# A change to a kernel

A Trainium2 kernel in Tile. Each change is traced through the code before it is run; then its result is given, and at the end why.

## The inputs

From the reference program:

~~~python
D_MODEL = 1024
BATCH = 1
SEQ = 256
DEPTH = 2
GRID_W = 64
CTX_LEN = 256
D_CONV = 512
CONV_K = 31
D_SSD = 512
SSD_HEADDIM = 64
SSD_HEADS = D_SSD // SSD_HEADDIM
SSD_GROUPS = 2
SSD_STATE = 128
SSD_CONV_K = 5
SSD_CHUNK = 128
D_BC = SSD_GROUPS * SSD_STATE
D_XBC = D_SSD + 2 * D_BC
D_MIX = D_CONV + D_SSD
D_IN = 2 * D_CONV + D_SSD + D_XBC + 2 * SSD_HEADS
MOE_GROUPS = 4
MOE_PER_GROUP = 4
N_EXPERTS = MOE_GROUPS * MOE_PER_GROUP
MOE_TOPK = 2
EXPERT_FF = 256
RMS_EPS = 1e-6
LN_EPS = 1e-5
DEPTH_2 = 4
CHUNK = 64
N_MIXERS = 3
EPS = 1e-6
N_FOX = (DEPTH_2 + 2) // 3
N_S5 = (DEPTH_2 + 1) // 3
N_POOL = DEPTH_2 // 3
FOX_HEADS = 16
FOX_HEAD_DIM = D_MODEL // FOX_HEADS
Q_BLOCK = 128
FOX_IN = 3 * D_MODEL + FOX_HEADS
FORGET_BIAS_CENTER = 3.0
S5_GROUP = 16
S5_GROUPS = D_MODEL // S5_GROUP
S5_STATE = 64
S5_DT_MIN = 1e-3
S5_DT_MAX = 1e-1
POOL_WINDOWS = (2, 4, 8, 16)
POOL_GROUPS = len(POOL_WINDOWS)
POOL_WIDTH = D_MODEL // POOL_GROUPS
F32 = jnp.float32
def setup_inputs(seed=0):
    out = dict(first_inputs(seed))
    for name, value in second_inputs(seed + 1).items():
        if name != "x":
            out[name + "_2"] = value
    return out
def setup_inputs(seed=0):
    import zlib
    import numpy as np
    out = dict(_drawn_inputs(seed))
    spreads = {}
    factors = {'g_mix': 3.019,
     'conv_ln_g': 5.606,
     'conv_ln_b': 5.427,
     'ssd_conv_b': 7.797,
     'd_skip': 64.0,
     'ssd_norm_g': 8.363,
     'b_router_group': 39.857,
     'b_router_expert': 27.828,
     's5_a_re_2': 64.0,
     's5_b_re_2': 2.92,
     's5_b_im_2': 2.849,
     's5_c_re_2': 2.9,
     's5_c_im_2': 2.858,
     'pool_b_2': 8.0,
     'g_ffn': 4.906,
     'conv_b': 2.727}
    for name, (base, spread) in spreads.items():
        noise = np.random.default_rng([zlib.crc32(name.encode()), seed]).standard_normal(out[name].shape)
        drawn = base * np.exp(spread * noise) if base else spread * noise
        out[name] = jnp.asarray(drawn.astype(out[name].dtype))
    for name, factor in factors.items():
        out[name] = (out[name] * factor).astype(out[name].dtype)
    return out
~~~

## The kernel

This version passes the check below. Parts that the changes do not touch are left out, as marked.

~~~python
from contextlib import ExitStack
import concourse.bass as bass
import concourse.tile as tile
from concourse import mybir
from concourse._compat import with_exitstack
F32 = mybir.dt.float32
F32R = mybir.dt.float32r
I32 = mybir.dt.int32
BF16 = mybir.dt.bfloat16
AF = mybir.ActivationFunctionType
ALU = mybir.AluOpType
AX = mybir.AxisListType
PSUM = bass.MemoryType.PSUM
P = 128
D = 1024
KC = D // P
# ... lines 17 to 20 left out
class Net:
# ... lines 22 to 26 left out
    def mm(self, out, a, b, start, stop):
        self.nc.tensor.matmul(out, a, b, start=start, stop=stop, skip_group_check=True)
    def mm3(self, out, wh, wl, xh, xl, start, stop):
        self.mm(out, wh, xh, start, False)
        self.mm(out, wh, xl, False, False)
        self.mm(out, wl, xh, False, stop)
    def split(self, hi, lo, src, lo_eng=None):
        self.nc.scalar.activation(hi, src, AF.Copy)
        (lo_eng or self.nc.vector).tensor_tensor(lo, src, hi.bitcast(F32), op=ALU.subtract)
    def wpool(self, c, raw, w):
        self.wp = c.enter_context(self.tc.tile_pool(name="weights", bufs=1))
        self.wbufs = raw, w
    def raw(self, src, a, n):
        r = self.wp.tile([P, a, n], F32, name="raw", tag="raw", bufs=self.wbufs[0])
        self.nc.sync.dma_start(r, src)
        return r
    def piece(self, src, shape, lo_eng=None, pool=None, n=2):
        p, n = (pool, n) if pool else (self.wp, self.wbufs[1])
        wh = p.tile([P] + shape, F32R, name="wh", tag="wh", bufs=n)
        wl = p.tile([P] + shape, F32R, name="wl", tag="wl", bufs=n)
        self.split(wh, wl, src, lo_eng)
        return wh, wl
    def consts(self):
# ... lines 50 to 58 left out
        cp = self.c1p
# ... lines 60 to 88 left out
    def columns(self, name, parts, q):
        nc = self.nc
        n = sum(r for _, r in parts)
        t = self.tmp.tile([n, P], F32, name="colraw", tag="colraw", bufs=2)
        at = 0
        for ap, r in parts:
            q.dma_start(t[at:at + r], ap)
            at += r
        ps = self.pm.tile([P, n], F32, name="colps", tag="mm")
        nc.tensor.transpose(ps, t, self.ident[:n, :n])
        o = self.c1p.tile([P, n], F32, name=name)
        nc.vector.tensor_copy(o, ps)
        return o
    def rstd(self, r, ps, n, eps=0):
        self.nc.scalar.activation(r, ps, AF.Sqrt, bias=self.eps[:, eps:eps + 1], scale=1.0 / n)
        self.nc.vector.reciprocal(r, r)
    def block1(self):
        nc, tc, i = self.nc, self.tc, self.i
        with ExitStack() as c1:
            self.wpool(c1, 5, 3)
            self.c1p = c1.enter_context(tc.tile_pool(name="consts1", bufs=1))
            self.consts()
            self.big = c1.enter_context(tc.tile_pool(name="big", bufs=1))
            self.hs = [self.x, self.big.tile([P, KC, T], F32, name="hc")]
# ... lines 113 to 118 stand in the diff
                    self.tmp = c2.enter_context(tc.tile_pool(name="tmp", bufs=1))
                    self.pm = c2.enter_context(tc.tile_pool(name="pm", bufs=8, space=PSUM))
                    self.mmtag, self.t2b = "mm", 5
                    if l == 0:
# ... lines 123 to 125 left out
    def load_x(self):
        nc, i = self.nc, self.i
        c16 = self.tmp.tile([16, P], F32, name="c16")
        nc.scalar.dma_start(c16[0:8], i["c"].rearrange("a (k p) -> (a k) p", p=P))
        nc.scalar.dma_start(c16[8:16], i["c_ctx"].rearrange("(k p) -> k p", p=P))
        ps = self.pm.tile([P, 16], F32, name="c16p", tag="mm")
        nc.tensor.transpose(ps, c16, self.ident[:16, :16])
# ... lines 133 to 147 stand in the diff
            for s in range(2):
                for j in range(2):
                    nc.tensor.transpose(ps[:, 2 * s + j], xr[s][:, j, k * P:(k + 1) * P], self.ident)
# ... lines 151 to 160 stand in the diff
        m = lambda n: i[n][l].rearrange("k (c p) -> (k c) p", p=P)
        p1 = self.columns(f"pv{l}", [(v("b_ada"), 48), (v("g_mix"), 8), (v("g_ffn"), 8), (v("conv_b"), 4),
                                     (v("conv_ln_g"), 4), (v("conv_ln_b"), 4), (v("ssd_conv_b"), 8),
                                     (v("ssd_norm_g"), 4)], q)
# ... lines 165 to 169 left out
        cp = self.c1p
        dsk = cp.tile([P, 4], F32, name=f"dsk{l}")
        for e in range(2):
            q.dma_start(dsk[64 * e:64 * e + 64],
                        i["d_skip"][l].rearrange("(a c e) -> a e c", e=2, a=1)[:, e].broadcast_to([64, 4]))
        dtb = cp.tile([P, 16], F32, name=f"dtb{l}")
        q.dma_start(dtb, i["dt_bias"][l].rearrange("(a d) h -> a (d h)", a=1).broadcast_to([P, 16]))
        al = cp.tile([P, 16], F32, name=f"al{l}")
        q.dma_start(al, i["a_log"][l].rearrange("(a d) h -> a (d h)", a=1).broadcast_to([P, 16]))
        r.update(dsk=dsk, dtb=dtb, a=al)
        self.PV[l] = r
# ... lines 181 to 223 stand in the diff
    def vec(self, l, v, k, s):
        return self.AD[l][:, 8 * v + k, s:s + 1]
    def ssq_begin(self, streams):
        self.ssq, self.ssn = self.pm.tile([P, streams * T], F32, name="ssq", tag="mm"), streams
    def ssq_add(self, k):
        n = self.ssn * T
        sq = self.tmp.tile([P, n], F32, name="sq", tag="t2", bufs=self.t2b)
        for s in range(self.ssn):
            self.nc.scalar.activation(sq[:, s * T:s * T + T], self.hs[s][:, k], AF.Square)
        self.mm(self.ssq, self.ones, sq, k == 0, k == KC - 1)
    def ssq_end(self):
        r = self.rs1 = self.rsn[0][:, :2 * T] if self.ssn == 2 else self.rsn[1]
        self.nc.scalar.activation(r, self.ssq, AF.Sqrt, bias=self.eps[:, 0:1], scale=1.0 / D)
        self.nc.vector.reciprocal(r, r)
    def modulated(self, l, which, streams, out_f=None, each=None):
# ... lines 239 to 241 left out
        xh = self.b16("xh")
        xl = self.b16("xl")
        for k in range(KC):
            t = self.tmp.tile([P, n], F32, name="nrm", tag="t2", bufs=self.t2b)
# ... lines 246 to 252 stand in the diff
            if each:
                each(k, xh, xl)
        return xh, xl
    def b16(self, name, dt=F32R, shape=None):
        return self.big.tile(shape or [P, KC, 2 * T], dt, name=name, tag="b16", bufs=5)
    def mixer(self, l):
        nc, i = self.nc, self.i
        last = l == 1
        NS = 1 if last else 2
        NX = T * NS
        win = i["w_in"][l].rearrange("(k p) n -> p k n", p=P)
        wdr = self.raw(win[:, :, 2560:2576], KC, 16)
        wd = self.wp.tile([P, KC, 32], F32R, name="wd32", tag="wh", bufs=self.wbufs[1])
        self.split(wd[:, :, 0:16], wd[:, :, 16:32], wdr)
        rug = [self.raw(win[:, :, at:at + 256], KC, 256) for at in (0, 512)]
        w0 = [self.piece(r[:, :, 0:P], [KC, P]) for r in rug]
        p0 = [self.pm.tile([P, NX], F32, name="proj", tag="mm") for _ in range(2)]
        pt = self.pm.tile([32, 4 * P], F32, name="tmw", tag="mm")
        def first(k, xh, xl):
            self.mm(pt, wd[:, k], xh[:, k], k == 0, False)
            self.mm(pt, wd[:, k], xl[:, k], False, k == KC - 1)
# ... lines 274 to 277 left out
        pd = self.turned(pt, 16, 4, self.pm, self.tmp, "mm")
# ... lines 279 to 282 left out
        nc.scalar.activation(a, pv["a"], AF.Exp)
        nc.vector.tensor_scalar(a, a, -1.0, None, op0=ALU.mult)
        nc.vector.tensor_tensor(dt, pd[:, :, 0:16], bc(pv["dtb"]), op=ALU.add)
# ... lines 286 to 294 stand in the diff
        convs = []
        def conv(n):
            while n and convs:
                if next(convs[0], self) is self:
                    convs.pop(0)
                else:
# ... lines 301 to 308 stand in the diff
                rug = [self.raw(win[:, :, at:at + 256], KC, 256) for at in (256, 768)]
            pu, pg = p0 if c == 0 else [proj(*self.piece(r[:, :, b * P:b * P + P], [KC, P]), NX) for r in rug]
            convs.append(self.conv31(l, c, self.gated(c, pu, pg, NS), cz, NS))
            step(4)
        rows = self.decays(dta, NS)
        xbc = self.b16("xbc", F32)
        xdt = self.b16("xdt", F32)
        for a in range(4):
            r = self.raw(win[:, :, 1536 + 256 * a:1792 + 256 * a], KC, 256)
            for b in range(2):
                c = 2 * a + b
                ns = 1 if last and c >= 6 else 2
                ps = proj(*self.piece(r[:, :, b * P:b * P + P], [KC, P]), ns * T)
                self.conv5(l, c, ps, xbc, ns)
                step(5)
        for a in range(2):
            r = self.raw(win[:, :, 1024 + 256 * a:1280 + 256 * a], KC, 256)
            for b in range(2):
                ps = proj(*self.piece(r[:, :, b * P:b * P + P], [KC, P]), NX)
# ... lines 328 to 331 left out
        if not last:
            self.params(1, nc.gpsimd)
        ssq = self.pm.tile([P, NX], F32, name="ssq", tag="mm")
        self.ssd(l, xbc, xdt, cz, dt, dta, rows, NS, ssq, conv, self.conv_norm(l, cz, NX))
        mh = self.b16("mh")
        ml = self.b16("ml")
        r = self.tmp.tile([P, NX], F32, name="rstd", tag="rstd", bufs=1)
# ... lines 339 to 344 stand in the diff
            if k0 == 0:
                if m % 2 == 0:
                    ws["raw"] = self.raw(wo[:, :, P * m:P * m + 256], KC, 256)
                ws[m] = self.piece(ws["raw"][:, :, m % 2 * P:m % 2 * P + P], [KC, P])
                ps[m] = self.pm.tile([P, NX], F32, name="wout", tag="mm")
            for k in range(k0, k1):
                self.mm3(ps[m], ws[m][0][:, k], ws[m][1][:, k], mh[:, k, :NX], ml[:, k, :NX], k == 0, k == KC - 1)
        for m in range(3):
            wout(m, 0, 4)
        for k in range(4):
            nc.vector.scalar_tensor_tensor(xbc[:, k, :NX], xbc[:, k, :NX], pv["snorm"][:, k:k + 1], r, op0=ALU.mult, op1=ALU.mult)
            self.split(mh[:, 4 + k, :NX], ml[:, 4 + k, :NX], xbc[:, k, :NX])
        self.ssq_begin(NS)
        for m in range(KC):
            wout(m, 4 if m < 3 else 0, KC)
            for s in range(NS):
                sl = slice(s * T, s * T + T)
                o = self.hs[s][:, m]
                nc.vector.scalar_tensor_tensor(o, ps[m][:, sl], self.vec(l, 2, m, s), o, op0=ALU.mult, op1=ALU.add)
# ... lines 364 to 367 left out
    def turned(self, ps, n, TC, pm, tmp, tag):
        nc = self.nc
        o = tmp.tile([2 * n, TC * P], F32, name="tmo", tag="t2", bufs=self.t2b)
        nc.scalar.copy(o, ps)
        pt = pm.tile([P, TC, 2 * n], F32, name="tmt", tag=tag)
        for j in range(TC):
            nc.tensor.transpose(pt[:, j], o[:, j * P:j * P + P], self.ident[:2 * n, :2 * n])
# ... lines 375 to 381 stand in the diff
        nc.vector.tensor_scalar(u, e, 1.0, None, op0=ALU.add)
        nc.scalar.activation(g, u, AF.Ln)
        nc.vector.tensor_scalar(m, u, 1.0, None, op0=ALU.is_equal)
# ... lines 385 to 390 left out
    def gated(self, c, pu, pg, NS):
        nc = self.nc
        sg = self.tmp.tile([P, NS * T], F32, name="sg", tag="t2", bufs=self.t2b)
# ... lines 394 to 410 left out
    def conv31(self, l, c, v, cz, NS):
# ... lines 412 to 417 left out
        if c < 2:
            v4 = vp.rearrange("p (r w) -> p r w", r=4)
            o = x.rearrange("p (r w) -> p r w", r=4)
            for k in range(31):
                ops[0].append((o, v4[:, :, k:k + 64], k))
        else:
            for d in (0, -3, -2, -1, 1, 2, 3):
                a, b = max(0, -64 * d), min(T, T - 64 * d)
                ops[0].append((x[:, a:b], vp[:, a + 64 * d:b + 64 * d], 15 + d))
        if NS == 2:
            for k in range(31):
                ops[1].append((cz[:, c, T:2 * T], vc[:, k:k + T], k))
        for n in range(31):
            for o in ops:
                if n < len(o):
                    dst, src, k = o[n]
                    if n == 0:
                        nc.vector.tensor_scalar(dst, src, w(k), bias, op0=ALU.mult, op1=ALU.add)
                    else:
                        nc.vector.scalar_tensor_tensor(dst, src, w(k), dst, op0=ALU.mult, op1=ALU.add)
            yield
    def conv5(self, l, c, ps, xbc, ns):
        nc, pv = self.nc, self.PV[l]
        xr = self.tmp.tile([P, ns, T + 4], F32, name="xr", tag="t2", bufs=self.t2b)
        nc.gpsimd.memset(xr[:, :, 0:2], 0.0)
        nc.gpsimd.memset(xr[:, :, T + 2:T + 4], 0.0)
        nc.scalar.activation(xr[:, :, 2:T + 2], ps.rearrange("p (s t) -> p s t", s=ns), AF.Copy)
        y = self.tmp.tile([P, ns, T], F32, name="c5", tag="t2", bufs=self.t2b)
        w = lambda k: pv["sconv_w"][:, k, c:c + 1]
        nc.vector.tensor_scalar(y, xr[:, :, 0:T], w(0), pv["sconv_b"][:, c:c + 1], op0=ALU.mult, op1=ALU.add)
        for k in range(1, 5):
            nc.vector.scalar_tensor_tensor(y, xr[:, :, k:k + T], w(k), y, op0=ALU.mult, op1=ALU.add)
        nc.scalar.activation(xbc[:, c, :ns * T], y, AF.Silu)
    def conv_norm(self, l, cz, NX):
        nc, pv = self.nc, self.PV[l]
        t = lambda n: self.tmp.tile([P, NX], F32, name=n, tag="t2", bufs=self.t2b)
        pm = self.pm.tile([P, NX], F32, name="mu", tag="mm")
# ... lines 455 to 457 left out
        nc.scalar.activation(mu, pm, AF.Copy, scale=1.0 / 512)
# ... lines 459 to 461 left out
        ps = self.pm.tile([P, NX], F32, name="ssq", tag="mm")
# ... lines 463 to 470 left out
        self.rstd(r, ps, 512, eps=1)
# ... lines 472 to 477 left out
    def decays(self, dta, NS):
        nc, tmp, pm = self.nc, self.tmp, self.pm
        def parts(t, src):
            nc.gpsimd.memset(t.bitcast(F32), 0.0)
            nc.scalar.activation(t[0:16], src, AF.Copy)
            nc.vector.tensor_tensor(t[32:48], src, t[0:16].bitcast(F32), op=ALU.subtract)
        rows = []
        for s in range(NS):
# ... lines 486 to 488 left out
            rows.append(tmp.tile([P, 2, 2, P], F32R, name="rt", tag="rt", bufs=2))
            parts(rows[s], pr)
# ... lines 491 to 495 left out
        ef = tmp.tile([16, 2, T], F32, name="ef", tag="t2", bufs=self.t2b)
# ... lines 497 to 504 left out
        for q in range(2):
            nc.scalar.activation(cols[:, q], pc[:, q], AF.Copy, scale=1.0 if q else -1.0)
        return rows, erow, cols
    def scaled(self, j, xbc, xdt, dt):
        nc = self.nc
        hd = lambda t: t.rearrange("p (h d) -> p h d", d=64)
        pt = self.pm.tile([P, 512], F32, name="ptx", tag="mm")
        for c in range(4):
            nc.tensor.transpose(pt[:, c * P:c * P + P], xbc[:, c, j * P:j * P + P], self.ident)
        for d in range(2):
            nc.vector.tensor_tensor(hd(xdt[:, 2 * j + d]), hd(pt), dt[:, j, 8 * d:8 * d + 8, None].to_broadcast([P, 8, 64]), op=ALU.mult)
    def ssd(self, l, xbc, xdt, cz, dt, dta, rows, NS, ssq, conv, cnorm):
        nc, pv, tmp, pm = self.nc, self.PV[l], self.tmp, self.pm
        RT, erow, cols = rows
        hd = lambda t: t.rearrange("p (h d) -> p h d", d=64)
        xd = lambda j, d: xdt[:, 2 * j + d]
        st = self.b16("st", F32)
# ... lines 522 to 524 left out
        es = self.b16("es", F32, [P, 4, 6, P])
        def states():
# ... lines 527 to 537 left out
            for j in (2, 3):
                pt = pm.tile([P, 512], F32, name="ptx", tag="mm")
                js = slice(j * P, j * P + P)
                for c in range(4):
                    nc.tensor.transpose(pt[:, c * P:c * P + P], xbc[:, c, js], self.ident)
                for d in range(2):
                    nc.vector.tensor_tensor(hd(xw[:, j - 2, d]), hd(pt), wst[:, j - 2, 8 * d:8 * d + 8, None].to_broadcast([P, 8, 64]), op=ALU.mult)
# ... lines 545 to 547 left out
                nc.scalar.activation(bt[:, j - 2], pb, AF.Copy)
                yield
            for d in range(2):
                ph = pm.tile([P, 512], F32, name="ph", tag="mm")
                for g in range(2):
                    gs = slice(g * T, g * T + T)
                    for j in range(2):
                        self.mm(ph[:, gs], bt[:, j, g], xw[:, j, d, gs], j == 0 and g == 0, j == 1)
                nc.scalar.activation(h0[:, d], ph, AF.Copy)
                yield
        def finish(s, c):
            sl = slice(s * T, s * T + T)
            y = xbc[:, c, sl]
            nc.gpsimd.tensor_tensor(y, y, cz[:, 4 + c, sl], op=ALU.mult)
            sq = tmp.tile([P, T], F32, name="sq", tag="t2", bufs=self.t2b)
            nc.scalar.activation(sq, y, AF.Square)
            return lambda: self.mm(ssq[:, sl], self.ones, sq, c == 0 and s == NS - 1, c == 3)
        def carry(c):
            y, cT = xbc[:, c, 0:T], xbc[:, 6 + c // 2, 0:T]
            pz = pm.tile([P, 2, T], F32, name="pz", tag="mm")
            eA = tmp.tile([P, 2, T], F32, name="eA", tag="t2", bufs=self.t2b)
            for e in range(2):
# ... lines 570 to 573 left out
                hs = slice(64 * e, 64 * e + 64)
                nc.scalar.activation(eA[hs], pA[hs], AF.Copy)
# ... lines 576 to 581 left out
        def head(n, s, c, e):
# ... lines 583 to 603 left out
                pys[s, c] = pm.tile([P, T], F32, name="py", tag="mm")
# ... lines 605 to 611 left out
            if e:
                y = xbc[:, c, s * T:s * T + T]
                nc.vector.scalar_tensor_tensor(y, y, pv["dsk"][:, c:c + 1], py, op0=ALU.mult, op1=ALU.add)
                later.append((s, c))
        live, n, before = [], 0, states()
        todo = [(s, c, e) for s in reversed(range(NS)) for c in range(4) for e in range(2)]
        half = len(todo) // 2
        sums = []
        while todo or live or later:
            if todo:
                live.insert(0, head(n, *todo.pop(0)))
            live = [g for g in live if next(g, self) is not self]
            while sums:
                sums.pop(0)()
            if next(before, self) is self and later:
                s, c = later.pop(0)
                if s == 0:
                    carry(c)
                sums.append(finish(s, c))
            if n < half:
                conv(8)
            elif n == half:
# ... lines 634 to 641 stand in the diff
        for _ in cnorm:
            pass
    def moe(self, l, cap):
        nc, tc, i = self.nc, self.tc, self.i
        NS = 2 if l == 0 else 1
        NT, TC = NS * T, 2 * NS
        FAR = 1 << 20
        with ExitStack() as c2:
            self.t2b = 3
            tmp = self.tmp = c2.enter_context(tc.tile_pool(name="etmp", bufs=1))
            dr = c2.enter_context(tc.tile_pool(name="edram", bufs=1, space=bass.MemoryType.DRAM))
            td = dr.tile([NT, D], F32, name="td")
            yd = dr.tile([2 * NT, D], F32, name="yd")
# ... lines 655 to 657 left out
            self.mmtag = "py"
            wg = [i[n][l].rearrange("e (k p) f -> e p k f", p=P) for n in ("w_gate", "w_up")]
            wdn = i["w_down"][l].rearrange("e (f p) n -> e p f n", p=P)
            xh, xl, pos, sel, comb, kk = self.route(l, NS, NT, TC, td, tmp, pe)
            slots = self.slots(cap, TC, pos, sel, comb, kk, tmp, pe, FAR)
            xy = self.b16("xy", F32, [P, 4, D])
            nc.gpsimd.memset(xy[:, 0:2], 0.0)
            next(slots)
            gt = self.b16("gt", F32R, [P, 2, 2, KC, P])
            idx = {}
            def gather(e):
                gidx, _, _ = self.slot[e // 4]
# ... lines 670 to 673 left out
            for e in range(N_EXP):
                gather(e)
                if e == 0:
                    over = self.overflow(cap, TC, pos, sel, comb, kk, tmp, pe, od, wd, FAR)
                if e % 4 == 1:
                    next(slots, None)
                gh, gl = self.gathered(xy[:, e % 2], gt[:, e % 2], cap, pe)
                _, sidx, wcol = self.slot[e // 4]
                q = slice(e % 4, e % 4 + 1)
# ... lines 683 to 689 stand in the diff
                    wc = tmp.tile([P, TC], F32, name="wc")
                    for dst, src in ((oc, od), (wc, wd)):
                        nc.sync.dma_start(dst, src[:, bass.ds(e, 1)].rearrange("(j p) a -> p (j a)", p=P), allow_slow_non_contiguous=True)
                    one = lambda a: a[bass.ds(e, 1)].rearrange("a p k f -> p (a k) f")
                    for j in range(TC):
                        js = slice(j * P, j * P + P)
                        self.expert(lambda k: xh[:, k, js], lambda k: xl[:, k, js], P, one(wg[0]), one(wg[1]), one(wdn),
                                    wc[:, j:j + 1], oc[:, j:j + 1], yd, NT, tmp, pe, xy[:, 2 + j % 2])
            self.combine(l, NS, TC, yd, tmp, pe)
    def gathered(self, t, o, cap, pe):
        nc = self.nc
        gh, gl = o[:, 0], o[:, 1]
        for b in range(2):
# ... lines 703 to 706 left out
            s = slice(4 * b, 4 * b + 4)
            self.split(gh[:, s, :cap], gl[:, s, :cap], px[:, :, :cap])
        return [gh[:, :, :cap], gl[:, :, :cap]]
    def expert(self, xh, xl, n, wg, wu, wd, wcol, sidx, yd, NT, tmp, pe, y):
        nc = self.nc
        r = [self.raw(wg, KC, 256), self.raw(wu, KC, 256)]
        rd = self.raw(wd, 2, D)
        gu = pe.tile([P, 2, 256], F32, name="gu", bufs=2)
        for b in range(2):
            for q in range(2):
                wh, wl = self.piece(r[q][:, 4 * b:4 * b + 4], [4, 256])
                for kk in range(4):
                    k = 4 * b + kk
                    self.mm(gu[:n, q], xh(k), wh[:, kk], k == 0 and q == 0, False)
                    self.mm(gu[:n, q], xh(k), wl[:, kk], False, False)
                    self.mm(gu[:n, q], xl(k), wh[:, kk], False, k == KC - 1)
# ... lines 723 to 730 left out
        self.split(hh[:, :, :n], hl[:, :, :n], ph[:, :, :n])
        py = pe.tile([P, 2, 512], F32, name="py", bufs=1)
        for f in range(2):
            wh, wl = self.piece(rd[:, f], [D])
            for q in range(2):
                qs = slice(512 * q, 512 * q + 512)
                self.mm(py[:n, q], hh[:, f, :n], wh[:, qs], f == 0, False)
                self.mm(py[:n, q], hh[:, f, :n], wl[:, qs], False, False)
                self.mm(py[:n, q], hl[:, f, :n], wh[:, qs], False, f == 1)
        nc.scalar.activation(y[:n], py[:n].rearrange("p a b -> p (a b)"), AF.Copy, scale=wcol[:n])
        nc.gpsimd.indirect_dma_start(out=yd, out_offset=bass.IndirectOffsetOnAxis(ap=sidx[:n], axis=0), in_=y[:n], in_offset=None,
                                     bounds_check=2 * NT - 1, oob_is_err=False)
    def first_max(self, v, n, tmp, shape):
        nc = self.nc
        m = tmp.tile([P] + shape[:-1], F32, name=n + "m")
        o = tmp.tile([P] + shape, F32, name=n + "o")
        o1 = tmp.tile([P] + shape[:-1], F32, name=n + "1")
        b = lambda t: t[:, :, None].to_broadcast([P] + shape)
        nc.vector.tensor_reduce(m, v, axis=AX.X, op=ALU.max)
        nc.vector.tensor_tensor(o, v, b(m), op=ALU.is_equal)
        nc.vector.tensor_tensor(o, o, self.desc[:, None, :].to_broadcast([P] + shape), op=ALU.mult)
# ... lines 752 to 771 stand in the diff
        def each(k, xh, xl):
            pt = pr.tile([P, TC, P], F32, name="xt", tag="px", bufs=2)
            for j in range(TC):
                nc.tensor.transpose(pt[:, j], f[:, k, j * P:j * P + P], self.ident)
# ... lines 776 to 787 stand in the diff
        t1 = lambda n: tmp.tile([P, TC], F32, name=n)
        t4 = lambda n: tmp.tile([P, TC, 4], F32, name=n)
        t16 = lambda n: tmp.tile([P, TC, 16], F32, name=n)
# ... lines 791 to 800 left out
        _, gp = softmax(g, gm, "g")
# ... lines 802 to 821 left out
        sel, kk, comb = t16("sel"), t16("kk"), t16("comb")
# ... lines 823 to 827 left out
        for dst, src in ((sel, s4), (kk, o2), (comb, w4)):
            nc.vector.tensor_tensor(q16(dst), src[:, :, None, :].to_broadcast([P, TC, 4, 4]), o44, op=ALU.mult)
# ... lines 830 to 833 left out
            for jj in range(j):
                self.mm(pp[:, j], self.onesb, selb[:, jj], jj == 0, False)
            self.mm(pp[:, j], self.LTb, selb[:, j], j == 0, True)
# ... lines 837 to 843 stand in the diff
        G = N_EXP // 4
        c = tmp.tile([P, TC, N_EXP, 7], BF16, name="rc")
        ip = tmp.tile([P, 1], I32, name="ip")
# ... lines 847 to 851 left out
        nc.vector.tensor_copy(c[:, :, :, 3], kk)
# ... lines 853 to 858 left out
        pm = tmp.tile([P, TC, N_EXP], F32, name="pm1")
        nc.vector.scalar_tensor_tensor(pm, pos, 1.0, sel, op0=ALU.add, op1=ALU.mult)
        nc.vector.tensor_scalar(pm, pm, 1.0, None, op0=ALU.subtract)
        sl = tmp.tile([P, P], I32, name="sli")
        nc.gpsimd.iota(sl, pattern=[[1, P]], base=0, channel_multiplier=0)
        slf = tmp.tile([P, P], F32, name="slf")
        nc.gpsimd.tensor_copy(slf, sl)
        self.slot = []
        for g in range(4):
            gs = slice(G * g, G * g + G)
# ... lines 869 to 888 left out
            self.slot.append((gidx, sidx, wcol))
            yield
    def overflow(self, cap, TC, pos, sel, comb, kk, tmp, pr, od, wd, FAR):
# ... lines 892 to 904 left out
        nc.vector.tensor_tensor(r, kk, row[:, :, None].to_broadcast([P, TC, N_EXP]), op=ALU.add)
# ... lines 906 to 912 left out
    def combine(self, l, NS, TC, yd, tmp, pe):
        nc = self.nc
        y = yd.rearrange("(j p k) d -> j p k d", p=P, k=2)
        yt = self.b16("yt", F32, [P, 2, 2, D])
        self.ssq, self.ssn = pe.tile([P, NS * T], F32, name="ssq", tag="gu", bufs=2), NS
        for j in range(TC):
            t = yt[:, j % 2]
            nc.sync.dma_start(t, y[j])
            ts = slice(j % 2 * P, j % 2 * P + P)
            for b in range(2):
                bs = slice(512 * b, 512 * b + 512)
                (nc.gpsimd if b else nc.vector).tensor_tensor(t[:, 0, bs], t[:, 0, bs], t[:, 1, bs], op=ALU.add)
            for b in range(2):
# ... lines 926 to 929 left out
                h = self.hs[j // 2]
# ... lines 931 to 934 left out
                sq = tmp.tile([P, 4, P], F32, name="sq", tag="t2", bufs=self.t2b)
# ... lines 936 to 939 left out
    def block2(self):
        nc, tc, i = self.nc, self.tc, self.i
        with ExitStack() as c1:
# ... lines 943 to 945 left out
            self.pm = c1.enter_context(tc.tile_pool(name="pm2", bufs=1, space=PSUM))
# ... lines 947 to 949 left out
            with tc.tile_pool(name="s5p", bufs=1) as self.sp:
                steps = self.s5_setup()
                self.fox(0, self.V["ffn"][0], lambda: [next(steps, None) for _ in range(2)])
                for _ in steps:
                    pass
            with tc.tile_pool(name="s5c", bufs=1) as sp:
                with tc.tile_pool(name="s5u", bufs=1) as su:
                    self.s5_table(sp, su)
                    self.ffn(0, self.V["mix"][1])
                with tc.tile_pool(name="s5t", bufs=1) as st:
                    self.s5(st, self.V["ffn"][1])
            with tc.tile_pool(name="cnt", bufs=1) as ct:
# ... lines 962 to 968 left out
    def bank(self, shape, dt=F32):
        return self.pm.tile(shape, dt, name="mm", tag="mm", bufs=8)
    def acc(self):
        b = [self.bank([P, 2, T]) for _ in range(KC // 2)]
# ... lines 973 to 975 left out
    def columns2(self, parts, pool):
        nc = self.nc
        n = sum(r for _, r in parts)
        t = self.tmp.tile([n, P], F32, name="colraw", tag="colraw", bufs=1)
        at = 0
        for ap, r in parts:
            nc.gpsimd.dma_start(t[at:at + r], ap)
            at += r
        ps = self.bank([P, n])
# ... lines 985 to 988 left out
    def setup2(self):
        nc, i = self.nc, self.i
        v = lambda n: i[n].rearrange("... (k p) -> (... k) p", p=P) if len(i[n].shape) == 1 else i[n].rearrange("l (k p) -> (l k) p", p=P)
# ... lines 992 to 1006 left out
    def rstd2(self, ps):
        r = self.tmp.tile([P, T], F32, name="rstd", tag="rstd", bufs=2)
        self.nc.scalar.activation(r, ps, AF.Sqrt, bias=self.eps[:, 0:1], scale=1.0 / D)
# ... lines 1010 to 1016 left out
    def prep(self, k):
        nc = self.nc
        x = self.x[:, k]
        if self.g is not None:
            s = self.g[:, k:k + 1]
            nc.scalar.activation(self.gh[:, k], x, AF.Copy, scale=s)
            nc.vector.scalar_tensor_tensor(self.gl[:, k], x, s, self.gh[:, k].bitcast(F32), op0=ALU.mult, op1=ALU.subtract)
        self.square(self.ssq, x, k)
# ... lines 1025 to 1031 left out
    def residual(self, src, g, last=False):
# ... lines 1033 to 1037 left out
    def ffn(self, l, gnext):
# ... lines 1039 to 1044 left out
        with self.tc.tile_pool(name="ffn", bufs=1) as fp:
            self.ffn_body(fp, w, wd, FF, acc, gh, gl, rs)
        self.residual(lambda m: acc[m], gnext)
    def ffn_body(self, fp, w, wd, FF, acc, gh, gl, rs):
        nc = self.nc
        down = None
        for c in range(FF // 256):
            r = [self.raw(w[:, :, q * FF + 256 * c:q * FF + 256 * c + 256], KC, 256) for q in range(2)]
            rd = self.raw(wd[:, 2 * c:2 * c + 2], 2, D)
            for s in range(2):
                f = 2 * c + s
                gu = self.bank([P, 2, T])
                for q in range(2):
                    wh, wl = self.piece(r[q][:, :, s * P:s * P + P], [KC, P])
# ... lines 1059 to 1076 left out
    def linear(self, w, src_h, src_l, emit):
        n = w.shape[2]
        kc = w.shape[1]
        for a in range(n // 256):
            r = self.raw(w[:, :, 256 * a:256 * a + 256], kc, 256)
            for b in range(2):
                wh, wl = self.piece(r[:, :, b * P:b * P + P], [kc, P])
# ... lines 1084 to 1087 left out
    def fox(self, j, gnext, aside=None):
        aside = aside or (lambda: None)
        with self.tc.tile_pool(name="fox", bufs=1) as fp:
            oh, ol = self.fox_body(j, fp, aside)
        self.linear_residual(self.i["fox_w_out_2"][j].rearrange("(k p) n -> p k n", p=P), oh, ol, gnext)
    def fox_body(self, j, fp, aside):
# ... lines 1094 to 1112 left out
        for q, at in ((0, 0), (1, 0), (2, P)):
# ... lines 1114 to 1121 left out
        for b in range(4):
            r = self.raw(w[:, :, 2 * D + 256 * b:2 * D + 256 * b + 256], KC, 256)
            pv = self.bank([P, 2, 256])
            for h in range(2):
                wh, wl = self.piece(r[:, 4 * h:4 * h + 4], [4, 256])
# ... lines 1127 to 1138 left out
        for a in range(4):
            rq = self.raw(w[:, :, 256 * a:256 * a + 256], KC, 256)
            rk = self.raw(w[:, :, D + 256 * a:D + 256 * a + 256], KC, 256)
            for b in range(2):
                qk = t("qk", [P, 2, T])
                for q, (raw, sc) in enumerate(((rq, 0.125), (rk, 1.0))):
                    wh, wl = self.piece(raw[:, :, b * P:b * P + P], [KC, P])
# ... lines 1146 to 1155 left out
        for _ in pend:
# ... lines 1157 to 1165 left out
    def heads(self, c, qk, v, c48, oh, ol, t):
        nc = self.nc
        ps = []
# ... lines 1169 to 1190 left out
        for e in range(2):
# ... lines 1192 to 1194 left out
            pt = t("pt", [P, 3, P], 3)
# ... lines 1196 to 1218 left out
    def pool_layer(self, g, gnext):
        with self.tc.tile_pool(name="pool", bufs=1) as fp:
            self.pool_body(g, gnext, fp)
    def pool_body(self, g, gnext, fp):
# ... lines 1223 to 1225 left out
        wp = i["pool_w_2"][0]
        self_rs = self.rs
        self.prep_begin(gnext)
        for gi in range(4):
            ic = self.ic[:, gi]
            r = self.raw(wp[gi].rearrange("(k p) n -> p k n", p=P), 2, 256)
            wh, wl = self.piece(r, [2, 256])
# ... lines 1233 to 1259 left out
    def s5_setup(self):
        nc, i = self.nc, self.i
        v = nc.vector
        NS = 32
        sp = self.sp
        arena, at = sp.tile([P, 4096], F32, name="s5a"), [0]
# ... lines 1266 to 1296 left out
        ang, lo, kk = big(), big(), big()
# ... lines 1298 to 1347 left out
        for q, n in enumerate(("s5_c_re_2", "s5_c_im_2")):
            pad = pads[q]
            nc.gpsimd.memset(pad, 0.0)
            src = i[n][0].rearrange("(m q e) c p -> q e c m p", q=4, e=2)
# ... lines 1352 to 1371 left out
    def s5_table(self, sp, su):
        nc = self.nc
        NS = 32
# ... lines 1375 to 1413 left out
    def s5(self, st, gnext):
# ... lines 1415 to 1422 left out
        def state(m, a):
# ... lines 1424 to 1429 left out
            A, B, Z = t("A", [P, 2, T], 3), t("B", [P, 2, T], 3), t("Z", [P, 2, T], 2)
# ... lines 1431 to 1439 left out
            A, B = t("A", [P, 2, T], 3), t("B", [P, 2, T], 3)
# ... lines 1441 to 1451 left out
        def turn(*new):
            live[:] = [g for g in [*new, *live] if next(g, self) is not self]
        raw = None
        for m in range(KC + 1):
            if m < KC:
                if m % 2 == 0:
                    raw = self.raw(w[:, :, P * m:P * m + 256], KC, 256)
                wh, wl = self.piece(raw[:, :, m % 2 * P:m % 2 * P + P], [KC, P])
# ... lines 1460 to 1476 left out
        for a in range(4):
            rv = [self.raw(wg[:, :, q * D + 256 * a:q * D + 256 * a + 256], KC, 256) for q in range(2)]
            for b in range(2):
                m = 2 * a + b
                ps = []
                for q in range(2):
                    wh, wl = self.piece(rv[q][:, :, b * P:b * P + P], [KC, P])
# ... lines 1484 to 1525 left out
~~~

## The check

Each version is built for the chip and then run in the instruction-level simulator with its race detector on. The run must end, and the outputs must be finite and agree with the reference within bounds. A version can fail by a data race, a semaphore race, a deadlock, NaN or inf, wrong values, a read of memory that it has not written, or a refusal by the build. The simulator fills memory that was never written with NaN and refuses most reads of bytes that still belong to an earlier tile. Tile gives a tile its slot at its first write; tiles of one tag take their slots in the order in which the code first writes them, while other ready work may be reordered; a deadlock over slots is found when the kernel is built.

## Change 1, to the kernel above

~~~diff
--- before.py
+++ after.py
@@ -113,6 +113,9 @@
             self.AD = [self.c1p.tile([P, 48, 2], F32, name=f"AD{l}") for l in range(2)]
             self.A = [self.c1p.tile([P, 2, KC, 2], F32, name=f"A{l}") for l in range(2)]
             self.PV = [None, None]
+            self.adar = self.c1p.tile([P, 4, P], F32, name="adar")
+            nc.gpsimd.memset(self.adar, 0.0)
+            self.turns = []
             self.adag = [self.ada(0), self.ada(1)]
             for l in range(2):
                 with ExitStack() as c2:
@@ -133,15 +136,18 @@
         sc = self.tmp.tile([P, 16], F32, name="silc")
         nc.scalar.activation(sc, ps, AF.Silu)
         self.sc4 = self.c1p.tile([P, KC, 4], F32R, name="sc4")
+        self.sc2 = self.c1p.tile([P, KC, 2], F32, name="sc2")
         src = sc.rearrange("p (s k) -> p k s", s=2)
         nc.vector.tensor_copy(self.sc4[:, :, 0:2], src)
         nc.vector.tensor_tensor(self.sc4[:, :, 2:4], src, self.sc4[:, :, 0:2].bitcast(F32), op=ALU.subtract)
-        self.fill(1)
+        nc.vector.tensor_copy(self.sc2, src)
+        self.fill(3)
         xr = []
         for s, name in enumerate(("x", "ctx")):
-            xr.append(self.raw(i[name].rearrange("a (j p) d -> p (a j) d", p=P), 2, D))
+            xr.append(self.b16("xr", F32, [P, 2, D]))
+            nc.sync.dma_start(xr[s], i[name].rearrange("a (j p) d -> p (a j) d", p=P))
         self.params(0, nc.scalar)
-        self.fill(1)
+        self.fill(3)
         self.ssq_begin(2)
         for k in range(KC):
             ps = self.pm.tile([P, 4, P], F32, name="xps", tag="mm")
@@ -151,10 +157,10 @@
             for s in range(2):
                 (nc.scalar.copy if s else nc.vector.tensor_copy)(self.hs[s][:, k], ps[:, 2 * s:2 * s + 2].rearrange("p j t -> p (j t)"))
             self.ssq_add(k)
-            if k % 4 == 3:
-                self.fill(1)
+            self.fill(1)
         self.ssq_end()
-        self.fill(4)
+        self.fill(2)
+        self.ada_flush()
     def params(self, l, q):
         i = self.i
         v = lambda n: i[n][l].rearrange("(k p) -> k p", p=P)
@@ -181,43 +187,56 @@
     def ada(self, l):
         nc, i = self.nc, self.i
         w = i["w_ada"][l].rearrange("(k p) n -> p k n", p=P)
-        AD, A = self.AD[l], self.A[l]
-        for b in range(3):
-            rows = self.c1p.tile([P, 4, P], F32, name="adar", tag="adar", bufs=1)
-            nc.gpsimd.memset(rows, 0.0)
-            for a in range(4):
-                g = 4 * b + a
-                ps = self.pm.tile([4, 512], F32, name="adaps", tag=self.mmtag)
-                for half in range(2):
-                    r = self.raw(w[:, 4 * half:4 * half + 4, 512 * g:512 * g + 512], 4, 512)
-                    for q in range(2):
-                        wh, wl = self.piece(r[:, 2 * q:2 * q + 2], [2, 512], None if l == 0 and b == 0 else nc.gpsimd)
-                        for kk in range(2):
-                            k = 4 * half + 2 * q + kk
-                            self.mm(ps, self.sc4[:, k], wh[:, kk], k == 0, False)
-                            self.mm(ps, self.sc4[:, k], wl[:, kk], False, k == 7)
-                    if half == 0:
-                        yield
-                nc.scalar.activation(rows[32 * a:32 * a + 4], ps.rearrange("p (j n) -> p j n", j=4), AF.Copy)
-                if a < 3:
-                    yield
+        AD, A, rows = self.AD[l], self.A[l], self.adar
+        raw = [None]
+        def prep(u):
+            g, half, q = u // 4, u // 2 % 2, u % 2
+            if q == 0:
+                raw[0] = self.raw(w[:, 4 * half:4 * half + 4, 512 * g:512 * g + 512], 4, 512)
+            r = raw[0][:, 2 * q:2 * q + 2]
+            return r if l else self.piece(r, [2, 512], nc.gpsimd if u >= 16 else None)
+        def turn(b):
             pv = self.PV[l]
             pt = self.pm.tile([P, 4, P], F32, name="adat", tag=self.mmtag)
             for j in range(4):
                 nc.tensor.transpose(pt[:, j], rows[:, j], self.ident)
             pt = pt.rearrange("p j (a r) -> p a j r", r=32)
-            sl = slice(16 * b, 16 * b + 16)
-            o = AD[:, sl].rearrange("p (a j) s -> p a j s", j=4)
+            o = AD[:, 16 * b:16 * b + 16].rearrange("p (a j) s -> p a j s", j=4)
             for a in range(4):
                 nc.vector.tensor_tensor(o[:, a], pt[:, a, :, 0:2], pv["b_ada"][:, 16 * b + 4 * a:16 * b + 4 * a + 4, None].to_broadcast([P, 4, 2]), op=ALU.add)
-            nc.vector.tensor_tensor(o, o, pt[:, :, :, 2:4], op=ALU.add)
+            if l == 0:
+                nc.vector.tensor_tensor(o, o, pt[:, :, :, 2:4], op=ALU.add)
             if b != 1:
                 n, at, gn = (0, 8, "g_mix") if b == 0 else (1, 32, "g_ffn")
                 nc.vector.scalar_tensor_tensor(A[:, n], AD[:, at:at + 8], 1.0, pv[gn][:, :, None].to_broadcast([P, 8, 2]),
                                                op0=ALU.add, op1=ALU.mult)
+        ready = ps = None
+        for u in range(48):
+            cur = ready or prep(u)
+            ready = None if self.hold or u == 47 else prep(u + 1)
+            self.ada_flush()
+            if u % 4 == 0:
+                ps = self.pm.tile([4, 512], F32, name="adaps", tag=self.mmtag)
+            for kk in range(2):
+                k = 2 * (u % 4) + kk
+                if l:
+                    self.mm(ps[0:2], self.sc2[:, k], cur[:, kk], k == 0, k == 7)
+                else:
+                    self.mm(ps, self.sc4[:, k], cur[0][:, kk], k == 0, False)
+                    self.mm(ps, self.sc4[:, k], cur[1][:, kk], False, k == 7)
+            if u % 4 == 3:
+                a, n = u // 4 % 4, 2 if l else 4
+                nc.scalar.activation(rows[32 * a:32 * a + n], ps[0:n].rearrange("p (j n) -> p j n", j=4), AF.Copy)
+            if u % 16 == 15:
+                self.turns.append((turn, u // 16))
             yield
-    def fill(self, n):
-        for _ in range(n):
+    def ada_flush(self):
+        while self.turns:
+            f, b = self.turns.pop(0)
+            f(b)
+    def fill(self, n, hold=False):
+        for m in range(n):
+            self.hold = hold and m == n - 1
             for g in self.adag:
                 if next(g, self) is not self:
                     break
@@ -246,7 +265,7 @@
             f = self.tmp.tile([P, n], F32, name="nrmf", tag="t2", bufs=self.t2b) if out_f is None else out_f[:, k, :n]
             for s in range(streams):
                 sl = slice(s * T, s * T + T)
-                (nc.gpsimd if s else nc.vector).tensor_tensor(t[:, sl], self.hs[s][:, k], r[:, sl], op=ALU.mult)
+                (nc.gpsimd if s and not which else nc.vector).tensor_tensor(t[:, sl], self.hs[s][:, k], r[:, sl], op=ALU.mult)
                 nc.scalar.activation(f[:, sl], t[:, sl], AF.Identity, bias=self.vec(l, 3 * which, k, s),
                                      scale=self.A[l][:, which, k, s:s + 1])
             self.split(xh[:, k, :n], xl[:, k, :n], f)
@@ -286,9 +305,12 @@
         nc.vector.tensor_tensor(dt, dt, pd[:, :, 16:32], op=ALU.add)
         self.softplus(dt, dt, [4, 16])
         nc.vector.tensor_tensor(dta, dt, bc(a), op=ALU.mult)
+        l0 = [True] + 35 * [False]
         def proj(wh, wl, n):
             ps = self.pm.tile([P, n], F32, name="proj", tag="mm")
             for k in range(KC):
+                if k in (2, 6) and not last:
+                    self.fill(1, l0.pop())
                 self.mm3(ps, wh[:, k], wl[:, k], xh[:, k, :n], xl[:, k, :n], k == 0, k == KC - 1)
             return ps
         cz = self.b16("cz", F32)
@@ -301,8 +323,6 @@
                     n -= 1
         def step(n):
             conv(n)
-            if not last:
-                self.fill(1)
         for c in range(4):
             b = c % 2
             if c == 2:
@@ -339,6 +359,7 @@
         self.rstd(r, ssq, 512)
         for k in range(4):
             self.split(mh[:, k, :NX], ml[:, k, :NX], cz[:, k, :NX], nc.gpsimd)
+        self.router_weights(l)
         wo = i["w_out"][l].rearrange("(k p) n -> p k n", p=P)
         ws, ps = {}, {}
         def wout(m, k0, k1):
@@ -375,7 +396,7 @@
         return pt
     def softplus(self, out, x, shape, pool=None):
         nc = self.nc
-        t = lambda n: (pool or self.tmp).tile([x.shape[0]] + shape, F32, name=n, tag=n, bufs=1)
+        t = lambda n: (pool or self.tmp).tile([x.shape[0]] + shape, F32, name=n, tag=n if pool else "t2", bufs=1 if pool else self.t2b)
         e, u, g, m = t("sp_e"), t("sp_u"), t("sp_g"), t("sp_m")
         nc.scalar.activation(e, x, AF.Abs)
         nc.scalar.activation(e, e, AF.Exp, scale=-1.0)
@@ -634,8 +655,8 @@
                 conv(1000)
             else:
                 next(cnorm, None)
-            if l == 0 and n % 2 and n < 16:
-                self.fill(1)
+            if l == 1:
+                self.fill(1, n == 11)
             n += 1
         for f in sums:
             f()
@@ -683,7 +704,7 @@
                 self.expert(lambda k: gh[:, k], lambda k: gl[:, k], cap, wg[0][e], wg[1][e], wdn[e], wcol[:, q],
                             sidx[:, q], yd, NT, tmp, pe, xy[:, 2 + e % 2])
             if l == 0:
-                self.fill(8)
+                self.fill(12, True)
             with tc.If(over > 0):
                 with tc.For_i(0, N_EXP, 1) as e:
                     oc = tmp.tile([P, TC], I32, name="oc")
@@ -752,20 +773,23 @@
         nc.vector.tensor_reduce(o1, o, axis=AX.X, op=ALU.max)
         nc.vector.tensor_tensor(o, o, b(o1), op=ALU.is_equal)
         return m, o
+    def router_weights(self, l):
+        nc, i = self.nc, self.i
+        wr = self.wp.tile([P, KC, 20], F32, name="wr", tag="raw", bufs=self.wbufs[0])
+        br = self.c1p.tile([P, 20], F32, name="br", tag="br", bufs=1)
+        for n, at in (("group", slice(0, 4)), ("expert", slice(4, 20))):
+            nc.sync.dma_start(wr[:, :, at], i[f"w_router_{n}"][l].rearrange("(k p) n -> p k n", p=P))
+            nc.sync.dma_start(br[:, at], i[f"b_router_{n}"][l].rearrange("(a n) -> a n", a=1).broadcast_to([P, at.stop - at.start]))
+        wrs = self.c1p.tile([P, KC, 40], F32R, name="wrs", tag="wrs", bufs=1)
+        self.split(wrs[:, :, 0:20], wrs[:, :, 20:40], wr)
+        self.router = wrs, br
     def route(self, l, NS, NT, TC, td, tmp, pr):
         nc, i = self.nc, self.i
         if l == 0:
             self.desc = self.c1p.tile([P, 4], F32, name="desc")
             for q in range(4):
                 nc.vector.memset(self.desc[:, q:q + 1], float(4 - q))
-        wr = tmp.tile([P, KC, 20], F32, name="wr")
-        nc.gpsimd.dma_start(wr[:, :, 0:4], i["w_router_group"][l].rearrange("(k p) n -> p k n", p=P))
-        nc.gpsimd.dma_start(wr[:, :, 4:20], i["w_router_expert"][l].rearrange("(k p) n -> p k n", p=P))
-        br = tmp.tile([P, 20], F32, name="br")
-        nc.gpsimd.dma_start(br[:, 0:4], i["b_router_group"][l].rearrange("(a n) -> a n", a=1).broadcast_to([P, 4]))
-        nc.gpsimd.dma_start(br[:, 4:20], i["b_router_expert"][l].rearrange("(a n) -> a n", a=1).broadcast_to([P, 16]))
-        wrs = tmp.tile([P, KC, 40], F32R, name="wrs")
-        self.split(wrs[:, :, 0:20], wrs[:, :, 20:40], wr)
+        wrs, br = self.router
         f = self.b16("mf", F32)
         tt = self.b16("tt", F32).rearrange("p k t -> p (k t)")[:, :TC * D].rearrange("p (j d) -> p j d", j=TC)
         pl = pr.tile([40, TC * P], F32, name="tmw", tag="gu", bufs=2)
@@ -776,12 +800,16 @@
             (nc.vector.tensor_copy if k % 2 else nc.scalar.copy)(tt[:, :, k * P:k * P + P], pt)
             self.mm(pl, wrs[:, k], xh[:, k, :NT], k == 0, False)
             self.mm(pl, wrs[:, k], xl[:, k, :NT], False, k == KC - 1)
+            if l == 0:
+                self.fill(1)
+        if l == 0:
+            self.fill(2)
         xh, xl = self.modulated(l, 1, NS, f, each)
         for j in range(TC):
             nc.scalar.dma_start(td[j * P:j * P + P], tt[:, j])
         pl = self.turned(pl, 20, TC, pr, tmp, "ph")
         if l == 0:
-            self.fill(4)
+            self.fill(6)
         lg = tmp.tile([P, TC, 20], F32, name="lg")
         nc.vector.tensor_tensor(lg, pl[:, :, 0:20], br[:, None, :].to_broadcast([P, TC, 20]), op=ALU.add)
         nc.vector.tensor_tensor(lg, lg, pl[:, :, 20:40], op=ALU.add)
@@ -837,7 +865,7 @@
         pos = t16("pos")
         nc.vector.tensor_copy(pos, pp)
         if l == 0:
-            self.fill(4)
+            self.fill(4, True)
         return xh, xl, pos, sel, comb, kk
     def slots(self, cap, TC, pos, sel, comb, kk, tmp, pr, FAR):
         nc = self.nc
~~~

### Trace

1. Hunks, in order.
 - block1: `adar` [P,4,P] F32 in `c1p`, cleared once; `self.turns`.
 - load_x: new `sc2`; `xr` moves from tag "raw" to "b16"; fill counts become 3, 3, 8×1, 2, then `ada_flush()`.
 - ada: 48 units per layer, prefetch of the next unit, turns queued; tags raw, wh, wl, adaps, adat. `fill` gains `hold`.
 - modulated: engine choice for s = 1.
 - mixer: fills inside `proj`, `l0` list, `step` without fill, `router_weights`.
 - softplus: scratch in tag "t2".
 - ssd: fills move to l == 1.
 - moe and route: fill counts 12, 1 per k, 2, 6, 4; router weights come from `self.router`.

2. load_x. `fill(3)` runs units 0 to 2, the second `fill(3)` runs 3 to 5, the k loop 6 to 13, `fill(2)` 14 and 15. Unit 15 appends `(turn, 0)`, and the following `self.ada_flush()` runs it. It reads `self.PV[0]`, set by `self.params(0, nc.scalar)` earlier. It writes AD[0][:,0:16] and A[0][:,0], which the first modulated reads. `sc2` is written by `tensor_copy(self.sc2, src)` before any layer 1 unit. `xr` needs 2*1024*4 = 8192 bytes inside b16 slots of 8*2*T*4 = 16384 bytes. Closed.

3. Does `adar` hold valid data for the transposes? `memset` covers all rows; units 3, 7, 11, 15 write rows 0, 32, 64, 96 onward. Unit 19 overwrites rows 0:4 after the flush in unit 16, in program order, so Tile tracks the write after read. For layer 1 only `rows[32a:32a+2]` are fresh; columns 2:4 hold layer 0 residue, but `if l == 0` guards the add that reads them. Start partitions 0, 32, 64, 96 are quadrant starts. `ps[0:2]` matches `sc2[:, k]` with two columns, and both operands are F32. Closed.

4. Slots of tag "wh" (3) at entry to mixer 0. Unit 15 ran with hold False, so `ready = prep(16)` leaves one piece live until the first `proj` fill. Then `wd`, `w0[0]` and `w0[1]` are created, giving four wh tiles. Does this close a cycle? `w0[1]` needs one slot. `wd` is last read by `self.mm(pt, wd[:, k], xl[:, k], False, k == KC - 1)`, which depends on xh, xl and `wd`, on neither `w0[1]` nor unit 16. Since other ready work may be reordered, these eight trips can finish and free the slot. Tag wl has exactly three: unit 16 and the two `w0`. No certain cycle, though a small risk stays if the order on TensorE is kept strictly, since lines 274 to 277 are left out.

5. Slots inside `proj`, mixer 0. At k == 2 the live pieces are the current ada piece, the proj piece and the new prep: three. At k == 6 the oldest ada piece has been read already, so its slot is free. The next proj piece meets one ready ada piece. This fits 3. raw: two `rug` tiles plus at most two of ada, under 5. Closed.

6. Counts. `proj` calls in mixer 0: c = 1, 2, 3 give 6; xbc 8; the last loop 4; together 18, with two fills each, 36, equal to `[True] + 35 * [False]`. `pop()` takes from the end, so the 36th fill is held. Units 16 to 47 of layer 0 take 32; then the exhausted generator returns `self` and ada(1) runs units 0 to 3. Unit 47 of layer 0 has queued turn 2, and ada(1) unit 0 calls `self.ada_flush()`, so it runs. Its outputs reach moe 0 in time.

7. Layer 1 units. Route 0: `fill(2)`, 8 in `each`, 6, 4, that is units 4 to 23, the last held. After the expert loop, `fill(12, True)`: units 24 to 35. In ssd of layer 1, one fill per n: n = 0 is unit 36 and, if the loop gets that far, n = 11 is unit 47. Group boundaries fall at 4, 24 and 36, so no adaps group is open across the changes of pools at units 4 and 36. Turn 0 of layer 1 is queued at unit 15 and flushed in unit 16; turn 1 is queued at 31 and flushed at 32. `PV[1]` exists by then through `self.params(1, nc.gpsimd)`. Modulated of mixer 1 and the gate `self.vec(l, 2, m, s)` (columns 16 to 23) are covered.

8. Who runs turn 2 of layer 1? Unit 47 does `if u % 16 == 15: self.turns.append((turn, u // 16))` and then yields. The calls of `ada_flush` are two: the end of load_x, and inside the unit loop before that unit's matmuls. At unit 47 the inside call comes before the append. If ssd calls fill again at n = 12, the generator resumes, `range(48)` is exhausted and it returns with no flush; ada(0) is exhausted as well. `fill` itself ends at `break` and does not flush. Since `ada_flush` is a new name, unchanged left-out lines cannot call it. If ssd ends before n = 11, turn 2 is not even queued. Either way it never runs.

9. What depends on it? Turn 2 alone writes AD[1][:,32:48] and, through `n, at, gn = ... (1, 32, "g_ffn")`, A[1][:,1]. The replaced generator did this work inline after each b. In moe 1, `self.modulated(l, 1, NS, f, each)` issues an Identity activation with `scale=self.A[l][:, which, k, s:s + 1]`, which is A[1][:,1,k,0]. The tile is a `bufs=1` tile of `c1p`, and only its n = 0 half was written, by turn 0. The operand is therefore memory that nothing wrote, filled with NaN by the simulator. The shift `self.vec(l, 3, k, s)` is column 24 + k, which turn 1 did write. If that read were let through, the NaN would also spread through xh and the router; the gate `vec` 5 is unwritten itself.

10. Remaining places. `router_weights` splits `wr` into `wrs` and stores both before `route` reads `self.router`; `wr` is written whole by columns 0:4 and 4:20, and `br` likewise. Softplus without a pool takes four t2 tiles of the five in the mixer, which fits. In `modulated`, moving s = 1 to VectorE for which = 1 has legal SBUF operands. The new adaps matmuls go to a tile of their own with start at k == 0, and the Trainium skill's PSUM page says such a first matmul clears the bits of its bank in the quadrants written. That holds here for both layers.

11. Weighing. The wh pressure at mixer 0 would show at build if it were a cycle, but `wd` can be released without `w0[1]`, so it is only possible. The missing last flush is certain on every schedule: moe 1 reads A[1][:,1] and nothing has written it. The forecast is a read of never-written memory, met first as the scale of the layer 1 modulation; its visible form could also be the NaN it brings.

Verdict before the run: it reads memory that it has not written, or goes out of bounds (chance of passing: 4 in 100).

### Result

The version read memory that it had not written, or went out of bounds.

~~~text
RuntimeError: Attempt to read data for sbuf tensor A1_110 (id: 26) accessed memory that's uninitialized
~~~

## Trying a fix

Steps 8 and 9 found it. A1_110 in the message is A[1]; its half [:, 1] is written only by turn 2 of layer 1, which never runs. A repair must finish any units left after ssd and flush before the pools change.

~~~diff
--- before.py
+++ after.py
@@ -354,4 +354,7 @@
         ssq = self.pm.tile([P, NX], F32, name="ssq", tag="mm")
         self.ssd(l, xbc, xdt, cz, dt, dta, rows, NS, ssq, conv, self.conv_norm(l, cz, NX))
+        if last:
+            self.fill(12, True)
+            self.ada_flush()
         mh = self.b16("mh")
         ml = self.b16("ml")
~~~

The flush writes AD[1][:, 32:48] and A[1][:, 1] before moe 1 reads them, while tag mm still belongs to the mixer. If ssd reached n = 11, fill(12, True) finds both generators exhausted; otherwise it runs the missing units. The turn takes one of eight PSUM slots beside ssq and frees it before wout starts. The main risk is a numerical fault that the uninitialized read hid. Chance of passing: 88 in 100.

The patched version passed the check.

The read of unwritten bytes is gone and the outputs agree; the patched version was not run on a chip. The patch cures the fault and gives up nothing of the change. Three points need correcting: "before the pools change" is too strict, as `self.mmtag = "py"` serves `ada` in moe too; "exhausted" fails if n = 11 is the last trip, where `fill` harmlessly ends the generator; nothing orders "before wout starts".

## Why change 1 failed

The rule that decides the case, that most reads of bytes that nothing wrote, this scale among them, are refused, comes from the message and the check. A chip would be harmed too (not run): by the code, the scale and gate in `AD[1][:, 32:48]`, and `A[1][:, 1]` made from that scale, would be leftover bytes. The earlier kernel was protected by the inline writes at the end of each b.

The trace in hindsight. The forecast was right, and by the true cause. Step 8 decided it: "Either way it never runs." Step 9 named the right half of the right tile. Step 1 lists `adaps` and `adat` as tags, but they are names of tiles whose tag is `self.mmtag`. Step 3 is false in "Unit 19 overwrites rows 0:4 after the flush in unit 16": turn 0 of layer 0 had already run at the `ada_flush()` that ends load_x, so unit 16 has nothing to flush; the order it concludes still holds. Step 7's "n = 11 is unit 47" rested on the number of trips in `ssd`, whose `head` lines are partly left out. Step 8 covered both cases, and so does the patched version, whose pass does not tell which one occurs. The failing run got past the build, which settles the slot doubt of step 4. The spread of NaN in step 9 was not run, as the checker stopped at the read.

To carry over. Where a change turns inline work at the end of a generator into a queued callback, find the call that flushes the last entry of the last generator, and check that it stands before the first read of what the callback writes.
